# A change to a kernel

A Trainium2 kernel in Tile. Each change is traced through the code before it is run; then its result is given, and at the end why.

## The inputs

From the reference program:

~~~python
D_MODEL = 1024
BATCH = 1
SEQ = 256
DEPTH = 2
GRID_W = 64
CTX_LEN = 256
N_MIXERS = 2
N_A = (DEPTH + 1) // 2
N_B = DEPTH // 2
D_MIX = D_MODEL
CHUNK = 128
CM_GROUPS = 8
CM_GROUP_DIM = D_MIX // CM_GROUPS
SSM_GROUP = 16
SSM_GROUPS = D_MIX // SSM_GROUP
SSM_STATE = 64
PEER_HEADS = 8
PEER_KEYS = 128
PEER_EXPERTS = PEER_KEYS * PEER_KEYS
PEER_TOPK = 16
PEER_DKEY = 512
PEER_DHALF = PEER_DKEY // 2
PEER_BLOCK = 128
N_MOD = 6
EPS = 1e-6
kernel_name = "hybrid_gmlp_s5_peer_dit"
~~~

The reference program's inputs, by name, type and shape:

~~~text
x: float32 [1, 256, 1024]
c: float32 [1, 1024]
ctx: float32 [1, 256, 1024]
c_ctx: float32 [1024]
ada_w: float32 [2, 1024, 6144]
ada_b: float32 [2, 6144]
norm1_g: float32 [2, 1024]
norm2_g: float32 [2, 1024]
final_g: float32 [1024]
cm_w_in: float32 [1, 1024, 2048]
cm_ln_g: float32 [1, 1024]
cm_ln_b: float32 [1, 1024]
cm_w_s: float32 [1, 8, 128, 128]
cm_b_s: float32 [1, 8, 128]
cm_w_out: float32 [1, 1024, 1024]
ssm_w_in: float32 [1, 1024, 1024]
ssm_lam_re: float32 [1, 2, 64, 64]
ssm_lam_im: float32 [1, 2, 64, 64]
ssm_log_step: float32 [1, 2, 64]
ssm_b_re: float32 [1, 2, 64, 64, 16]
ssm_b_im: float32 [1, 2, 64, 64, 16]
ssm_c_re: float32 [1, 2, 64, 16, 64]
ssm_c_im: float32 [1, 2, 64, 16, 64]
ssm_d: float32 [1, 1024]
ssm_w_out: float32 [1, 1024, 2048]
peer_w_q: float32 [2, 1024, 4096]
peer_keys: float32 [2, 8, 2, 128, 256]
peer_u: float32 [2, 16384, 1024]
peer_v: float32 [2, 16384, 1024]
~~~

## The kernel

This version passes the check below. Parts that the changes do not touch are left out, as marked.

~~~python
import math
from contextlib import ExitStack
import concourse.bass as bass
import concourse.tile as tile
from concourse import mybir
from concourse._compat import with_exitstack
from concourse.masks import make_identity
F32 = mybir.dt.float32
F32R = mybir.dt.float32r
F16 = mybir.dt.float16
I32 = mybir.dt.int32
U32 = mybir.dt.uint32
# ... lines 13 to 15 left out
P = 128
D = 1024
KB = D // P
SEQ = 256
CTX = 256
T = SEQ + CTX
HEADS = 8
KEYS = 128
# ... lines 24 to 26 left out
GROUPS = 64
GC = 16
NST = 64
L = 8
NDENSE = 384
AHEAD0 = 64
WB = 2
# ... lines 34 to 39 left out
AHEAD1 = 48
M = SEQ // L
@with_exitstack
def tile_hybrid(ctx: ExitStack, tc: tile.TileContext, I, out, stop=None):
    nc = tc.nc
    cp = ctx.enter_context(tc.tile_pool(name="cp", bufs=1))
    ps = ctx.enter_context(tc.tile_pool(name="ps", bufs=1, space=bass.MemoryType.PSUM))
    dr = ctx.enter_context(tc.tile_pool(name="dr", bufs=1, space=bass.MemoryType.DRAM))
    banks = [list(range(8)), 0]
    def bank():
        b = banks[0][banks[1] % len(banks[0])]
        banks[1] += 1
        return ps.tile([P, 512], F32, name=f"bk{b}")
    def use_banks(*b):
        banks[0] = list(b)
    def load(dst, src):
        nc.sync.dma_start(dst, src)
    def pool(name, bufs=1, side=None):
        return tc.tile_pool(name=name, bufs=bufs, side=side, reuse_waits="tile")
    cT = cp.tile([P, KB, 2], F32, name="cT")
    load(cT, I["cc"].rearrange("(b p) t -> p b t", p=P))
    nc.scalar.activation(cT, cT, AF.Silu)
    ident = cp.tile([P, P], F32, name="ident")
    make_identity(nc, ident[:])
    ones = cp.tile([P, P], F32, name="ones")
    nc.vector.memset(ones, 1.0)
    XT = cp.tile([P, KB, T], F32, name="XT")
    ng = cp.tile([P, 5, KB], F32, name="ng")
    ab = cp.tile([P, 2, 48], F32, name="ab")
    load(ab, I["ada_b"])
    load(ng, I["norm_g"])
    def start(pl):
        load(XT[:, :, 0:SEQ], I["x"].rearrange("(b p) t -> p b t", p=P))
        for b in range(0, KB, 2):
            pos = pl.tile([P, 2, SEQ], F32, name="pos", bufs=2)
            load(pos, I["pos"][b * P:(b + 2) * P, :].rearrange("(b p) t -> p b t", p=P))
# ... lines 76 to 81 stand in the diff
        for a, n, s in ((A1, i, 8), (A2, 2 + i, 32)):
            if s <= f < s + 8:
                b = slice(f - s, f - s + nf)
                nc.vector.tensor_scalar(a[:, i, b], mod[:, i, f:f + nf, :], 1.0, None, op0=OP.add)
                nc.vector.tensor_tensor(a[:, i, b], a[:, i, b],
                                        ng[:, n, b].unsqueeze(2).to_broadcast([P, nf, 2]), op=OP.mult)
    def ada_pe(pa, f):
        pm = bank()
        for q in range(2):
            w = pa.tile([P, 4, 512], F32, name="adaw")
            load(w, I["ada_w0"][q * 512:(q + 1) * 512, f * 512:(f + 1) * 512].rearrange("(b p) f -> p b f", p=P))
            for b in range(4):
                nc.tensor.matmul(pm[0:2, :], cT[:, 4 * q + b, :], w[:, b, :], start=(q + b == 0), stop=(q + b == 4))
        row = pa.tile([2, 512], F32, name="adar")
        nc.scalar.copy(row, pm[0:2, :])
        pm = bank()
        for j in range(4):
            nc.tensor.transpose(pm[:, 2 * j:2 * j + 2], row[:, j * P:(j + 1) * P], ident[0:2, 0:2])
# ... lines 100 to 103 left out
    def ada_dve(pa, blocks):
        cB = pa.tile([P, 2, D], F32, name="cB", bufs=1)
        for t in range(2):
            load(cB[:, t], I["cr"][t:t + 1].to_broadcast([P, D]))
        nc.scalar.activation(cB, cB, AF.Silu)
        for i, f in blocks:
            w = pa.tile([P, D], F32, name="adat")
            r0 = f * P - (0 if i else 3 * D)
            load(w, I[f"ada_t{i}"][r0:r0 + P, :])
            for t in range(2):
                scr = pa.tile([P, D], F32, name="adas", bufs=1)
                nc.vector.scalar_tensor_tensor(scr, w, 1.0, cB[:, t], op0=OP.mult, op1=OP.mult,
                                               accum_out=mod[:, i, f, t:t + 1])
            if f % 8 == 7:
                m = mod[:, i, f - 7:f + 1, :]
                nc.vector.tensor_tensor(m, m, ab[:, i, f - 7:f + 1].unsqueeze(2).to_broadcast([P, 8, 2]), op=OP.add)
                scale_cols(i, f - 7, 8)
            yield
    def drain(g):
        for _ in g:
            pass
    SH1, G1, SH2, G2 = 0, 16, 24, 40
    PARTS = ((0, 0, SEQ), (1, SEQ, T))
# ... lines 127 to 134 left out
    def norm_add(pl, pm, b, t0, t1):
        sq = pl.tile([P, t1 - t0], F32, name="sq", bufs=2)
        nc.scalar.activation(sq, XT[:, b, t0:t1], AF.Square)
        nc.tensor.matmul(pm, ones, sq, start=(b == 0), stop=(b == KB - 1))
    def norm_end(pl, pm, n, r=None):
        v, y = (pl.tile([P, n], F32, name=f"{k}r") for k in "vy")
        if r is None:
            r = pl.tile([P, n], F32, name="rr")
        nc.vector.tensor_scalar(v, pm, 1.0 / D, EPS, op0=OP.mult, op1=OP.add)
        return rsqrt(v, r, y)
    def rstd(pl, t0, t1):
        pm = bank()[:, :t1 - t0]
        for b in range(KB):
            norm_add(pl, pm, b, t0, t1)
        return norm_end(pl, pm, t1 - t0)
    turn = [0]
    def split(hi, lo, src, dve=1, gps=1):
        turn[0] += 1
        nc.scalar.activation(hi, src, AF.Copy)
        e = nc.vector if turn[0] % (dve + gps) < dve else nc.gpsimd
        e.tensor_tensor(lo, src, hi.bitcast(F32), op=OP.subtract)
    def mm3(o, pairs):
        n = len(pairs)
        for i, ((ah, al), (bh, bl)) in enumerate(pairs):
            nc.tensor.matmul(o, ah, bh, start=(i == 0), stop=False)
            nc.tensor.matmul(o, ah, bl, start=False, stop=False)
            nc.tensor.matmul(o, al, bh, start=False, stop=(i == n - 1))
    def modulate(pl, r, i, a, sh, parts, keep=None):
        base, end = parts[0][1], parts[-1][2]
        for b in range(KB):
            u = pl.tile([P, end - base], F32, name="mu", bufs=2)
            for c, t0, t1, hh, hl in parts:
                x = u[:, t0 - base:t1 - base]
                bias = mod[:, i, sh + b, c:c + 1]
                nc.vector.scalar_tensor_tensor(x, XT[:, b, t0:t1], a[:, i, b, c:c + 1], r[:, t0 - base:t1 - base],
                                               op0=OP.mult, op1=OP.mult)
                nc.scalar.activation(hh[:, b], x, AF.Identity, bias=bias)
                nc.vector.scalar_tensor_tensor(hl[:, b], x, bias, hh[:, b].bitcast(F32), op0=OP.add, op1=OP.subtract)
                if keep is not None:
                    keep(b, c, t0, x, bias)
    def residual(src, i, b, gate, part, view=lambda x: x):
        c, c0, c1 = part
        nc.vector.scalar_tensor_tensor(view(XT[:, b, c0:c1]), src, mod[:, i, gate + b, c:c + 1],
                                       view(XT[:, b, c0:c1]), op0=OP.mult, op1=OP.add)
    def dump(ap):
        nc.sync.dma_start(out.rearrange("(b p) t -> p b t", p=P), ap)
    def gmlp(hh, hl, r, vpump, vdone, upump, mid, pump):
        n = T
        nj = n // P
        FC = 256
        nf = D // FC
        with ExitStack() as st:
            gw = st.enter_context(pool("gw", 2))
            pv = st.enter_context(pool("gm"))
            def weights(src, f, lo):
                w = gw.tile([P, KB, FC], F32, name="gww")
                load(w, src[:, f * FC:(f + 1) * FC].rearrange("(b p) f -> p b f", p=P))
                wh = gw.tile([P, KB, FC], F32R, name="gwh")
                wl = gw.tile([P, KB, FC], F32R, name="gwl")
# ... lines 194 to 204 left out
            def u_chunk(f):
                wh, wl = weights(I["cm_w_in"], f, (0, 1))
                for j in range(2):
                    pm = bank()
                    js = slice(j * P, (j + 1) * P)
# ... lines 210 to 235 left out
            for f in range(nf, 2 * nf):
                wh, wl = weights(I["cm_w_in"], f, (1, 2))
                for j in range(nj):
                    pm = bank()
                    js = slice(j * P, (j + 1) * P)
# ... lines 241 to 257 left out
            pg = st.enter_context(pool("gu"))
# ... lines 259 to 263 left out
            pn = ps.tile([P, 512], F32, name="bk7")
            for f in range(nf):
                wh, wl = weights(I["cm_w_out"], f, (1, 2))
                for j in range(2):
                    pm = bank()
                    js = slice(j * P, (j + 1) * P)
                    mm3(pm, [((wh[:, b, js], wl[:, b, js]), (uh[:, b], ul[:, b])) for b in range(KB)])
                    for part in PARTS:
                        residual(pm[:, part[1]:part[2]], 0, 2 * f + j, G1, part)
                    norm_add(pg, pn, 2 * f + j, 0, T)
                pump(3)
            norm_end(pg, pn, T, r)
    i128 = cp.tile([P, KEYS], F32, name="i128")
    nc.gpsimd.iota(i128, pattern=[[1, KEYS]], base=0, channel_multiplier=0,
                   allow_small_or_imprecise_dtypes=True)
    i16 = i128[:, 0:TOPK]
    iot = cp.tile([P, KEYS, 4], F16, name="iot")
    nc.vector.tensor_copy(iot, i128.unsqueeze(2).to_broadcast([P, KEYS, 4]))
# ... lines 282 to 287 left out
    def route(pr, S, gates, ids, kk, big={}):
# ... lines 289 to 292 left out
        for g in range(2):
            sv = pr.tile([P, HH, 2, TOPK], F32, name="sv")
            si = pr.tile([P, HH, 2, TOPK], U32, name="si")
            for h in range(HH):
                for k in range(2):
                    scr = pr.tile([P, KEYS], F32, name="scr")
# ... lines 299 to 319 left out
                nc.vector.tensor_tensor(oh, pf.unsqueeze(3).to_broadcast(full),
                                        i16[:, None, None, :].to_broadcast(full), op=OP.is_equal)
                nc.gpsimd.tensor_tensor(oh, oh, sf[:, :, half, :].unsqueeze(2).to_broadcast(full), op=OP.mult)
                nc.vector.tensor_reduce(kk[half][:, HH * g:HH * g + HH], oh, axis=AX.X, op=OP.add)
                yield 2.5
        if ids is not None:
            nc.vector.scalar_tensor_tensor(ids, kk[0], float(KEYS), kk[1], op0=OP.mult, op1=OP.add)
        te = pr.tile(m3, F32, name="te")
        nc.vector.tensor_tensor(te, tv, tv[:, :, 0:1].to_broadcast(m3), op=OP.subtract)
        nc.scalar.activation(te, te, AF.Exp)
        sm = pr.tile([P, HEADS], F32, name="sm")
        nc.vector.tensor_reduce(sm, te, axis=AX.X, op=OP.add)
# ... lines 332 to 348 stand in the diff
                wl = pw.tile([P, D], F32R, name="wql")
                split(wh, wl, w, *lo)
                for e in range(2):
# ... lines 352 to 361 stand in the diff
                    nc.tensor.transpose(pm[:, d * P:(d + 1) * P], wt[:, (4 * e + d) * P:(4 * e + d + 1) * P], ident)
                nc.scalar.copy(W[:, 4 * e:4 * e + 4, :], pm.rearrange("p (d m) -> p d m", d=4))
            nc.scalar.dma_start(wp_d[i][hk // 4][:, :, hk % 4 * KEYS:(hk % 4 + 1) * KEYS], W)
            yield
    def scores(i, pieces, S, done=lambda q: None, lo=(1, 2)):
        with pool(f"sc{i}", 2, side="right") as pw:
            for q in range(8):
                w = pw.tile([P, KB, 256], F32, name="wpi")
                load(w, wp_d[i][q // 2][:, :, (q % 2) * 256:(q % 2 + 1) * 256])
                wh = pw.tile([P, KB, 256], F32R, name="wph")
                wl = pw.tile([P, KB, 256], F32R, name="wpl")
                for b in range(0, KB, 2):
                    split(wh[:, b:b + 2], wl[:, b:b + 2], w[:, b:b + 2], *lo)
                for (hh, hl), s in zip(pieces, S):
                    pm = bank()
                    mm3(pm[:, :256], [((hh[:, b], hl[:, b]), (wh[:, b], wl[:, b])) for b in range(KB)])
                    nc.scalar.copy(s[:, q].rearrange("p k m -> p (k m)"), pm[:, :256])
                done(q)
    def add_back(i, acc, a0, m, p0=0):
        c = int(a0 >= SEQ)
        for q in range(2):
            pm = bank()
            for b in range(4):
                nc.tensor.transpose(pm[:, b * P:b * P + m], acc[p0:p0 + m, (4 * q + b) * P:(4 * q + b + 1) * P],
                                    ident[p0:p0 + m, p0:p0 + m])
            for b in range(4):
                residual(pm[:, b * P:b * P + m], i, 4 * q + b, G2, (c, a0, a0 + m))
    def gather_units(pg, i, hn, gates, ids, nh, finish, step=2):
        acc = pg.tile([P, D], F32, name="acc")
        dots = pg.tile([P, HEADS, TOPK], F32, name="dots")
        wts = pg.tile([P, HEADS, TOPK], F32, name="wts")
        def rows(table, h, k):
            r = pg.tile([P, D], F32, name="row", bufs=ROWS)
            tc.keep_in_program_order(nc.gpsimd.indirect_dma_start(
                out=r[:], out_offset=None, in_=I[f"peer_{table}{i}"],
                in_offset=bass.IndirectOffsetOnAxis(ap=ids[:, h, k:k + 1], axis=0)))
            return r
        for h in range(nh + 1):
            if h < nh:
                for k in range(TOPK):
                    r = rows("u", h, k)
                    scr = pg.tile([P, D], F16, name="gscr")
# ... lines 404 to 407 left out
                nc.scalar.activation(wts[:, h], dots[:, h], AF.Gelu_apprx_tanh)
# ... lines 409 to 424 left out
    def gate_units(pg, i, gates, kk, nt, g0, second):
        R = 4
        tr = pg.tile([P, 3, P], F32, name="jT", bufs=1)
        pm = bank()
# ... lines 429 to 434 left out
        gs = pg.tile([P, P], F32, name="gs", bufs=1)
# ... lines 436 to 471 left out
    def dense(pd, back_pool, i, n, hh, hl, ahead, keep, abanks, vbanks, during, between, pump,
              dve=(0, 1), vdve=(1, 1)):
        nb = (n + P - 1) // P
# ... lines 475 to 498 left out
        def back(k1):
# ... lines 500 to 515 left out
            wh = pb.tile([P, n], F32R, name="wh", bufs=WB + 1)
            wl = pb.tile([P, n], F32R, name="wl", bufs=WB + 1)
            split(wh, wl, w, 1, 0)
            first, last = k1 == 0, k1 == KEYS - 1
            for q in range(2):
# ... lines 521 to 523 left out
                for t in range(nb):
                    js = slice(t * P, min(n, (t + 1) * P))
# ... lines 526 to 553 left out
    def cmul(pool, orr, oi, ar, ai, br, bi, shape):
        t1 = pool.tile([P] + shape, F32, name=f"cm1_{shape[0]}")
        t2 = pool.tile([P] + shape, F32, name=f"cm2_{shape[0]}")
        nc.vector.tensor_tensor(t1, ar, br, op=OP.mult)
        nc.vector.tensor_tensor(t2, ai, bi, op=OP.mult)
        t3 = pool.tile([P] + shape, F32, name=f"cm3_{shape[0]}")
        t4 = pool.tile([P] + shape, F32, name=f"cm4_{shape[0]}")
        nc.vector.tensor_tensor(t3, ar, bi, op=OP.mult)
        nc.vector.tensor_tensor(t4, ai, br, op=OP.mult)
        nc.vector.tensor_sub(orr, t1, t2)
        nc.vector.tensor_add(oi, t3, t4)
    G = GROUPS
    bt_d = dr.tile([P, 2, G, P], F32, name="bt_d")
# ... lines 567 to 570 left out
    def s5_setup(pp, sm):
# ... lines 572 to 612 left out
        t1 = sm.tile([P, G], F32, name="dt1")
# ... lines 614 to 639 left out
    def s5_units(pw, cf, PB, PC, bdgs):
        sh = [P, 4, L, GC]
        def powers(o, src, pw_, sign):
            xr, xi = (src[:, r].unsqueeze(2).to_broadcast(sh) for r in range(2))
            yr, yi = (pw_[:, r].rearrange("p s g -> p g s").unsqueeze(3).to_broadcast(sh) for r in range(2))
            t = pw.tile(sh, F32, name="tp", bufs=4)
# ... lines 646 to 648 left out
            t = pw.tile(sh, F32, name="tp", bufs=4)
# ... lines 650 to 655 left out
        for q in range(16):
            gs = slice(q * 4, (q + 1) * 4)
            if q % 4 == 0:
                g16 = slice(q * 4, q * 4 + 16)
                b4 = pw.tile([P, 2, 16, GC], F32, name="b4")
                load(b4, I["s5_b"][:, :, g16].rearrange("r p g c -> p r g c"))
                c4 = pw.tile([P, 2, 16, GC], F32, name="c4")
                load(c4, I["s5_c"][:, :, g16].rearrange("r p g c -> p r g c"))
                bb = pw.tile([P, 2, 16, GC], F32, name="bb")
                fr, fi = (cf[:, r, g16].unsqueeze(2).to_broadcast([P, 16, GC]) for r in range(2))
                t = pw.tile([P, 16, GC], F32, name="tb")
# ... lines 667 to 669 left out
                t = pw.tile([P, 16, GC], F32, name="tb")
# ... lines 671 to 673 left out
            gl = slice((q % 4) * 4, (q % 4) * 4 + 4)
            Bd = pw.tile([P, 2] + sh[1:], F32, name="Bd", bufs=3)
            powers((Bd[:, 0], Bd[:, 1]), bb[:, :, gl], PB[:, :, :, gs], 1)
            BTq = pw.tile([P, 2, 4, P], F32, name="BTq", bufs=3)
            for r in range(2):
                pm = bank()
                for g in range(4):
                    nc.tensor.transpose(pm[:, g * P:(g + 1) * P], Bd[:, r, g].rearrange("p s c -> p (s c)"), ident)
                nc.scalar.copy(BTq[:, r], pm.rearrange("p (g n) -> p g n", g=4))
            nc.scalar.dma_start(bt_d[:, :, gs], BTq)
            yield
            bdg = bdgs[q % 3]
            for k, rows in enumerate((slice(0, 64), slice(64, 128), slice(0, 128))):
                nc.scalar.copy(bdg[rows, :, :, k * GC:(k + 1) * GC], bb[rows, :, gl])
            Cd = pw.tile([P, 2, 4, L + 1, GC], F32, name="Cd", bufs=3)
            nc.scalar.copy(Cd[:, 0, :, L, :], c4[:, 0, gl])
            nc.scalar.activation(Cd[:, 1, :, L, :], c4[:, 1, gl], AF.Copy, scale=-1.0)
            powers((Cd[:, 0, :, 0:L], Cd[:, 1, :, 0:L]), c4[:, :, gl], PC[:, :, :, gs], -1)
            nc.sync.dma_start(cd_d[:, :, gs], Cd[:, :, :, 0:L, :])
            wk = pw.tile([48, 4, 144], F32, name="wk", bufs=3)
            for g2 in range(2):
                pm = bank()
                for g in range(2):
                    for r in range(2):
                        nc.tensor.matmul(pm[:48, g * 144:(g + 1) * 144], bdg[:, r, 2 * g2 + g, :],
                                         Cd[:, r, 2 * g2 + g].rearrange("p s c -> p (s c)"), start=(r == 0), stop=(r == 1))
                nc.scalar.copy(wk[:, 2 * g2:2 * g2 + 2].rearrange("p g n -> p (g n)"), pm[:48, :288])
            nc.scalar.dma_start(w_d[:, gs, 0:7, :], wk[16:32, :, 16:128].rearrange("p g (j c) -> p g j c", c=GC))
# ... lines 702 to 751 stand in the diff
                cur = 0
                while n > 1:
                    n //= 2
                    k = cur % 2
                    ar, ai = pwr[:, 2 * k], pwr[:, 2 * k + 1]
                    ev = E[:, M:M + 2 * n].rearrange("p (m two) r g -> p two m r g", two=2)
# ... lines 758 to 767 stand in the diff
                    nc.gpsimd.tensor_tensor(t2, ev[:, 0, :, 1], bar, op=OP.mult)
                    nc.vector.tensor_sub(zr, zr, t1)
                    nc.vector.tensor_add(zi, zi, t2)
                    nc.vector.tensor_tensor(zr, zr, ev[:, 1, :, 0], op=OP.add)
                    nc.vector.tensor_tensor(zi, zi, ev[:, 1, :, 1], op=OP.add)
# ... lines 773 to 781 stand in the diff
                    nc.scalar.copy(HH[0:64, i], h[0:64])
# ... lines 783 to 795 stand in the diff
            with pool("s5r", 2) as pr:
                for b in range(KB):
                    gs = slice(b * 8, (b + 1) * 8)
                    Tm = pr.tile([P, 8, P], F32, name="Tm")
                    for s in range(L):
                        load(Tm[s * GC:(s + 1) * GC].rearrange("p g (j c) -> p g j c", c=GC),
                             w_d[:, gs, 7 - s:15 - s, :])
                    Cr = pr.tile([P, 2, 8, P], F32, name="Cr")
                    load(Cr, cd_d[:, :, gs].rearrange("p r g s c -> p r g (s c)"))
                    O = pr.tile([M, L, 8, GC], F32, name="O5")
                    for q in range(2):
                        pm = bank()
                        for g in range(4):
                            gl = 4 * q + g
                            gg = b * 8 + gl
                            o = pm[:M, g * P:(g + 1) * P]
                            nc.tensor.matmul(o, U8[:, gg, 0:M], Tm[:, gl, :], start=True, stop=False)
                            for r in range(2):
                                nc.tensor.matmul(o, HH[:, :, r, gg], Cr[:, r, gl, :], start=False, stop=(r == 1))
                        nc.scalar.copy(O[:, :, 4 * q:4 * q + 4, :].rearrange("p s g c -> p g s c"),
# ... lines 816 to 847 stand in the diff
        return gates, kk
    def run(*gens):
        gens = list(gens)
        while gens:
            for g in list(gens):
                try:
                    cost = next(g)
                except StopIteration:
                    gens.remove(g)
                    continue
                yield cost
    def chain(*gens):
        for g in gens:
            yield from g
    def spread(*items):
        state = [[g, n, a, b, 0] for g, n, a, b in items]
        def pump(t):
            for s in state:
                g, n, a, b, _ = s
                while s[4] < n * min((t - a) / (b - a), 1.0):
                    s[4] += next(g, None) or 1
        return pump
    def layer0():
        n = NDENSE
        low = ExitStack()
        p1 = low.enter_context(pool("h1", side="right"))
        hh1 = p1.tile([P, KB, T], F32R, name="hh1")
        hl1 = p1.tile([P, KB, T], F32R, name="hl1")
        tail = ExitStack()
        s5p = tail.enter_context(pool("s5p", side="right"))
        with pool("ada0", 3) as pa, pool("n1") as pn:
            ada_pe(pa, 0)
            with pool("s5s", side="right") as sm:
                tabs = s5_setup(s5p, sm)
            tables = s5_units(tail.enter_context(pool("s5w", 2, side="right")), *tabs)
            def go(k):
                for _ in range(k):
                    next(tables, None)
            ada_pe(pa, 1)
            start(pn)
            go(2)
            ada_pe(pa, 2)
            go(2)
            r = rstd(pn, 0, T)
            ada_pe(pa, 3)
            modulate(pn, r, 0, A1, SH1, [(c, t0, t1, hh1[:, :, t0:t1], hl1[:, :, t0:t1]) for c, t0, t1 in PARTS])
            ada_pe(pa, 4)
            ada_pe(pa, 5)
            go(12)
        late = ExitStack()
        units = []
        ada = []
        def vdone():
            drain(tables)
            tail.close()
            units.append(wprime_units(tail.enter_context(pool("wp0", 2, side="right")), 0, (1, 0)))
        def mid():
            drain(units[0])
            tail.close()
# ... lines 907 to 913 stand in the diff
        use_banks(*range(8))
        late.close()
        if stop == "gmlp":
            return
        with pool("hx") as ph, pool("hold", side="right") as pk, ExitStack() as hold:
            hh = ph.tile([P, KB, n], F32R, name="hxh")
            hl = ph.tile([P, KB, n], F32R, name="hxl")
            gk = [routes(ph, j) for j in range(4)]
            hn = pk.tile([P, D], F32, name="hn")
            ids = pk.tile([P, HEADS, TOPK], I32, name="ids")
            pg = hold.enter_context(pool("gth", side="right"))
            scr = ExitStack()
            pS = scr.enter_context(pool("S", side="right"))
            S = [pS.tile([P, HEADS, 2, KEYS], F32, name=f"S{j}") for j in range(3)]
            pr = scr.enter_context(pool("rt0", side="right"))
            s3 = ExitStack()
            S.append(s3.enter_context(pool("S3", side="right")).tile([P, HEADS, 2, KEYS], F32, name="S3"))
            with pool("hc") as pc:
                ch = pc.tile([P, KB, P], F32R, name="hch")
                cl = pc.tile([P, KB, P], F32R, name="hcl")
                with pool("n2", side="right") as pn:
                    pmn = [None]
                    def keep(b, c, t0, x, bias):
                        if t0 != n:
                            return
                        u = pn.tile([P, P], F32, name="ku", bufs=2)
                        nc.scalar.activation(u, x, AF.Identity, bias=bias)
                        if b % 4 == 0:
                            pmn[0] = bank()
                        nc.tensor.transpose(pmn[0][:, (b % 4) * P:(b % 4 + 1) * P], u, ident)
                        if b % 4 == 3:
                            nc.scalar.copy(hn[:, (b - 3) * P:(b + 1) * P], pmn[0])
                    modulate(pn, r2, 0, A2, SH2,
                             [(0, 0, SEQ, hh[:, :, 0:SEQ], hl[:, :, 0:SEQ]),
                              (1, SEQ, n, hh[:, :, SEQ:n], hl[:, :, SEQ:n]), (1, n, T, ch, cl)], keep)
                cut = [(hh[:, :, j * P:(j + 1) * P], hl[:, :, j * P:(j + 1) * P]) for j in range(3)] + [(ch, cl)]
                rt = [route(pr, S[j], gk[j][0], ids if j == 3 else None, gk[j][1]) for j in range(4)]
                scores(0, cut, S, lambda q: [next(rt[3]) for _ in range(3)] if q in (4, 6) else None)
            drain(rt[3])
            s3.close()
            gathers = gather_units(pg, 0, hn, gk[3][0], ids, HEADS, lambda acc: add_back(0, acc, n, P))
            pt = scr.enter_context(pool("gt0", 2, side="right"))
            ga = [gate_units(pt, 0, gk[j][0], gk[j][1], P, j * P // GT, nc.vector if j == 2 else nc.gpsimd) for j in range(3)]
            work = chain(rt[0], run(rt[1], ga[0]), run(rt[2], ga[1]), ga[2])
            with pool("de0", 2) as pd, ExitStack() as rs:
                early = EARLY0
                first = spread((work, 250, 0, 1), (gathers, early, 0, 1))
                rest = []
                def during(k):
                    first((k + 1) / (AHEAD0 - 6))
                def between():
                    drain(work)
                    scr.close()
                    pa = rs.enter_context(pool("ada1", 2, side="right"))
                    ada = ada_dve(pa, [(0, f) for f in range(40, 48)] + [(1, f) for f in range(16)])
                    cut = (AHEAD0 - KEEP0) / (2 * KEYS - AHEAD0)
                    rest.append(spread((gathers, MID0, 0.0, cut), (gathers, 128 - early - MID0, cut, 0.97), (ada, 24, cut, 0.9)))
                    use_banks(1)
                    rs.callback(lambda: [drain(gathers), drain(ada)])
                use_banks(2, 3, 4, 5, 6, 7)
                dense(pd, lambda: rs.enter_context(pool("db0", 2, side="right")), 0, n, hh, hl, AHEAD0, KEEP0, (0, 1), (2, 3, 4, 5, 6, 7),
# ... lines 975 to 997 stand in the diff
            cut = [(hh[:, :, j * P:(j + 1) * P], hl[:, :, j * P:(j + 1) * P]) for j in range(2)]
            pr = scr.enter_context(pool("rt1", 1, side="right"))
            rt = [route(pr, S[j], gk[j][0], None, gk[j][1]) for j in range(2)]
            scores(1, cut, S, lambda q: [next(rt[0]) for _ in range(3)] if q in (4, 6) else None)
            pt = scr.enter_context(pool("gt1", 2, side="right"))
            ga = [gate_units(pt, 1, gk[j][0], gk[j][1], P, j * P // GT, nc.vector if j == 1 else nc.gpsimd) for j in range(2)]
            work = chain(rt[0], run(rt[1], ga[0]), ga[1])
            with pool("de1", 2) as pd:
                units = spread((work, 160, 0, 1))
                def during(k):
                    units((k + 1) / (AHEAD1 - 6))
                def between():
                    drain(work)
                    scr.close()
                use_banks(2, 3, 4, 5, 6, 7)
                dense(pd, lambda: pd, 1, n, hh, hl, AHEAD1, 8, (0, 1), (4, 5, 6, 7), during, between, lambda t: None)
                use_banks(*range(8))
    layer0()
    if stop in ("gmlp", "peer0"):
        return dump(XT)
    layer1()
    if stop == "s5":
        return dump(XT)
    with pool("fin") as pf:
        r = rstd(pf, 0, SEQ)
        y = pf.tile([P, KB, SEQ], F32, name="yout")
        for b in range(KB):
            nc.vector.scalar_tensor_tensor(y[:, b], XT[:, b, 0:SEQ], ng[:, 4, b:b + 1], r, op0=OP.mult, op1=OP.mult)
        nc.sync.dma_start(out.rearrange("(b p) t -> p b t", p=P), y)
def _pos_embed():
    import numpy as np
    half = D // 2
# ... lines 1030 to 1033 left out
    r = np.repeat(np.arange(SEQ // 64, dtype=np.float32), 64)
    c = np.tile(np.arange(64, dtype=np.float32), SEQ // 64)
    return np.concatenate([one(r), one(c)], axis=-1).astype(np.float32)
def _layout(v):
# ... lines 1038 to 1040 left out
    cols = lambda a: a.reshape(-1, P).T
    a = {
        "x": c(v["x"][0].T), "ctx": c(v["ctx"][0].T), "pos": c(_pos_embed().T),
        "cc": c(np.stack([v["c"][0], v["c_ctx"]], axis=1)),
        "cr": c(np.stack([v["c"][0], v["c_ctx"]])),
        "ada_w0": c(v["ada_w"][0][:, :3 * D]), "ada_t0": c(v["ada_w"][0][:, 3 * D:].T), "ada_t1": c(v["ada_w"][1].T),
# ... lines 1047 to 1051 left out
        "ssm_w_in": c(v["ssm_w_in"][0]), "ssm_w_out": c(v["ssm_w_out"][0]), "ssm_d": c(cols(v["ssm_d"][0])),
        "lam": c(np.stack([v["ssm_lam_re"][0], v["ssm_lam_im"][0]]).transpose(0, 1, 3, 2).reshape(2, P, GROUPS)),
        "log_step": c(v["ssm_log_step"][0]),
        "s5_b": c(np.stack([v["ssm_b_re"][0], v["ssm_b_im"][0]]).transpose(0, 1, 3, 2, 4).reshape(2, P, GROUPS, GC)),
        "s5_c": c(np.stack([v["ssm_c_re"][0], v["ssm_c_im"][0]]).transpose(0, 1, 4, 2, 3).reshape(2, P, GROUPS, GC)),
# ... lines 1057 to 1060 left out
    for i in range(2):
        a[f"peer_ut{i}"] = c(v["peer_u"][i].reshape(KEYS, KEYS, KB, P).transpose(0, 3, 2, 1))
        a[f"peer_v{i}"] = c(v["peer_v"][i])
    return a
def kernel(**inputs):
# ... lines 1066 to 1072 left out
    I = {n: nc.dram_tensor(n, a.shape, _mybir.dt.from_np(a.dtype), kind="ExternalInput").ap()
         for n, a in arrays.items()}
    out = nc.dram_tensor("out", (D, SEQ), F32, kind="ExternalOutput").ap()
# ... lines 1076 to 1079 left out
~~~

## The check

Each version is built for the chip and then run in the instruction-level simulator with its race detector on. The run must end, and the outputs must be finite and agree with the reference within bounds. A version can fail by a data race, a semaphore race, a deadlock, NaN or inf, wrong values, a read of memory that it has not written, or a refusal by the build. The simulator fills memory that was never written with NaN and refuses most reads of bytes that still belong to an earlier tile. Tile gives a tile its slot at its first write; tiles of one tag take their slots in the order in which the code first writes them, while other ready work may be reordered; a deadlock over slots is found when the kernel is built.

## Change 1, to the kernel above

~~~diff
--- before.py
+++ after.py
@@ -76,6 +76,7 @@
             nc.vector.tensor_add(XT[:, b:b + 2, 0:SEQ], XT[:, b:b + 2, 0:SEQ], pos)
         load(XT[:, :, SEQ:T], I["ctx"].rearrange("(b p) t -> p b t", p=P))
     mod = cp.tile([P, 2, 48, 2], F32, name="mod")
+    r2 = cp.tile([P, T], F32, name="r2")
     A1 = cp.tile([P, 2, KB, 2], F32, name="A1")
     A2 = cp.tile([P, 2, KB, 2], F32, name="A2")
     def scale_cols(i, f, nf):
@@ -332,17 +333,17 @@
         nc.vector.reciprocal(sm, sm)
         nc.vector.tensor_tensor(gates, te, sm.unsqueeze(2).to_broadcast(m3), op=OP.mult)
     wp_d = [[dr.tile([P, KB, 512], F32, name=f"wp{i}_{q}") for q in range(4)] for i in range(2)]
-    def wprime_units(pw, i, lo=(1, 1)):
+    def wprime_units(pw, i, lo=(1, 1), nb=2):
         for hk in range(2 * HEADS):
             h, k = hk // 2, hk % 2
-            kT = pw.tile([P, 2, KEYS], F32, name="kT")
+            kT = pw.tile([P, 2, KEYS], F32, name="kT", bufs=nb)
             load(kT, I["peer_keys"][i, h, k].rearrange("(b p) m -> p b m", p=P))
-            kh = pw.tile([P, 2, KEYS], F32R, name="kh")
-            kl = pw.tile([P, 2, KEYS], F32R, name="kl")
+            kh = pw.tile([P, 2, KEYS], F32R, name="kh", bufs=nb)
+            kl = pw.tile([P, 2, KEYS], F32R, name="kl", bufs=nb)
             split(kh, kl, kT, 1, 0)
             pms = [bank() for _ in range(2)]
             for b in range(2):
-                w = pw.tile([P, D], F32, name="wqT", bufs=3)
+                w = pw.tile([P, D], F32, name="wqT", bufs=nb + 1)
                 r0 = h * 512 + k * 256 + b * P
                 load(w, I["peer_w_q"][i, r0:r0 + P, :])
                 wh = pw.tile([P, D], F32R, name="wqh")
@@ -352,10 +353,10 @@
                     es = slice(e * 512, (e + 1) * 512)
                     for n, (x, y) in enumerate(((kh, wh), (kh, wl), (kl, wh))):
                         nc.tensor.matmul(pms[e], x[:, b], y[:, es], start=(b + n == 0), stop=(b + n == 3))
-            wt = pw.tile([P, D], F32, name="wt")
+            wt = pw.tile([P, D], F32, name="wt", bufs=nb)
             nc.scalar.copy(wt[:, 0:512], pms[0])
             nc.vector.tensor_copy(wt[:, 512:1024], pms[1])
-            W = pw.tile([P, KB, KEYS], F32, name="wpo")
+            W = pw.tile([P, KB, KEYS], F32, name="wpo", bufs=nb)
             for e in range(2):
                 pm = bank()
                 for d in range(4):
@@ -702,50 +703,57 @@
             nc.scalar.dma_start(w_d[:, gs, 7, :], wk[32:48, :, 128:144])
             nc.scalar.dma_start(w_d[:, gs, 8:15, :], wk[0:16, :, 0:112].rearrange("p g (j c) -> p g j c", c=GC))
             yield
-    def s5():
+    def s5(r2, mid, late):
         NC_ = M + CTX // L
-        u_d = dr.tile([D, L, NC_], F32, name="u_d")
-        with pool("s5m") as pm_, pool("s5x", 2) as px:
-            uT = pm_.tile([P, KB, L, NC_], F32, name="uT5")
+        uy_d = dr.tile([KB, 8, GC, L, NC_], F32, name="u_d")
+        right = ExitStack()
+        pe = right.enter_context(pool("s5e", side="right"))
+        E = pe.tile([P, NC_, 2, G], F32, name="E5")
+        with pool("s5m") as pm_:
+            uX = pm_.tile([P, KB, L, M], F32, name="uX")
+            U8 = pm_.tile([P, G, NC_], F32, name="U8")
+            def injections(b, px):
+                gs = slice(b * 8, (b + 1) * 8)
+                for r in range(2):
+                    BT = px.tile([P, 8, P], F32, name="BT")
+                    load(BT, bt_d[:, r, gs])
+                    pm = bank()
+                    for g in range(8):
+                        nc.tensor.matmul(pm[:, g * 64:(g + 1) * 64], BT[:, g, :], U8[:, b * 8 + g, :],
+                                         start=True, stop=True)
+                    pv = pm.rearrange("p (g m) -> p m g", g=8)
+                    nc.scalar.copy(E[0:64, :, r, gs], pv[0:64])
+                    nc.vector.tensor_copy(E[64:128, 0:M, r, gs], pv[64:128, M - 1::-1])
+                    nc.vector.tensor_copy(E[64:128, M:NC_, r, gs], pv[64:128, NC_ - 1:M - 1:-1])
             with pool("s5h") as ph:
                 hh = ph.tile([P, KB, T], F32R, name="hT5h")
                 hl = ph.tile([P, KB, T], F32R, name="hT5l")
-                r = rstd(ph, 0, T)
-                modulate(ph, r, 1, A1, SH1, [(c, t0, t1, hh[:, :, t0:t1], hl[:, :, t0:t1]) for c, t0, t1 in PARTS])
-                for f in range(4):
-                    w = px.tile([P, KB, 256], F32, name="s5w")
-                    load(w, I["ssm_w_in"][:, f * 256:(f + 1) * 256].rearrange("(b p) f -> p b f", p=P))
-                    wh = px.tile([P, KB, 256], F32R, name="s5wh")
-                    wl = px.tile([P, KB, 256], F32R, name="s5wl")
-                    for q in range(2):
-                        split(wh[:, 4 * q:4 * q + 4], wl[:, 4 * q:4 * q + 4], w[:, 4 * q:4 * q + 4])
-                    for j in range(2):
+                with pool("s5n") as pn:
+                    r = rstd(pn, 0, T)
+                    modulate(pn, r, 1, A1, SH1, [(c, t0, t1, hh[:, :, t0:t1], hl[:, :, t0:t1]) for c, t0, t1 in PARTS])
+                with pool("s5x", 2) as px:
+                    for b in range(KB):
+                        w = px.tile([P, KB, P], F32, name="s5w")
+                        load(w, I["ssm_w_in"][:, b * P:(b + 1) * P].rearrange("(b p) f -> p b f", p=P))
+                        wh = px.tile([P, KB, P], F32R, name="s5wh")
+                        wl = px.tile([P, KB, P], F32R, name="s5wl")
+                        for q in range(2):
+                            split(wh[:, 4 * q:4 * q + 4], wl[:, 4 * q:4 * q + 4], w[:, 4 * q:4 * q + 4])
                         pm = bank()
-                        js = slice(j * P, (j + 1) * P)
-                        mm3(pm, [((wh[:, b, js], wl[:, b, js]), (hh[:, b], hl[:, b])) for b in range(KB)])
-                        nc.scalar.copy(uT[:, 2 * f + j].rearrange("p s m -> p m s"),
-                                       pm.rearrange("p (m s) -> p m s", s=L))
-            nc.sync.dma_start(u_d.rearrange("(b p) s m -> p b s m", p=P), uT)
+                        mm3(pm, [((wh[:, k], wl[:, k]), (hh[:, k], hl[:, k])) for k in range(KB)])
+                        uT = px.tile([P, L, NC_], F32, name="uT5")
+                        nc.scalar.copy(uT.rearrange("p s m -> p m s"), pm.rearrange("p (m s) -> p m s", s=L))
+                        nc.scalar.dma_start(uy_d[b].rearrange("g c s m -> (g c) s m"), uT)
+                        nc.vector.tensor_copy(uX[:, b], uT[:, :, 0:M])
+                        for s in range(L):
+                            load(U8[s * GC:(s + 1) * GC, b * 8:(b + 1) * 8, :], uy_d[b, :, :, s, :].rearrange("g c m -> c g m"))
+                        if b >= 2:
+                            injections(b - 2, px)
+                    for b in (KB - 2, KB - 1):
+                        injections(b, px)
             HH = pm_.tile([P, M, 2, G], F32, name="HH")
-            U8 = pm_.tile([P, G, NC_], F32, name="U8")
-            for s in range(L):
-                load(U8[s * GC:(s + 1) * GC], u_d[:, s, :].rearrange("(g c) m -> c g m", c=GC))
-            with pool("s5e") as pe:
-                E = pe.tile([P, NC_, 2, G], F32, name="E5")
-                for r in range(2):
-                    for q in range(8):
-                        BT = px.tile([P, 8, P], F32, name="BT")
-                        load(BT, bt_d[:, r, q * 8:(q + 1) * 8])
-                        pm = bank()
-                        for g in range(8):
-                            nc.tensor.matmul(pm[:, g * 64:(g + 1) * 64], BT[:, g, :], U8[:, q * 8 + g, :],
-                                             start=True, stop=True)
-                        pv = pm.rearrange("p (g m) -> p m g", g=8)
-                        gs = slice(q * 8, (q + 1) * 8)
-                        nc.scalar.copy(E[0:64, :, r, gs], pv[0:64])
-                        nc.vector.tensor_copy(E[64:128, 0:M, r, gs], pv[64:128, M - 1::-1])
-                        nc.vector.tensor_copy(E[64:128, M:NC_, r, gs], pv[64:128, NC_ - 1:M - 1:-1])
-                pwr = pe.tile([P, 6, G], F32, name="pwr")
+            with pool("s5t") as pt:
+                pwr = pt.tile([P, 6, G], F32, name="pwr")
                 nc.vector.tensor_copy(pwr[:, 0], a8r)
                 nc.vector.tensor_copy(pwr[:, 1], a8s[:, 1])
                 n = CTX // L
@@ -758,10 +766,10 @@
                     sh = [P, n, G]
                     bar = ar[:, None, :].to_broadcast(sh)
                     bai = ai[:, None, :].to_broadcast(sh)
-                    zr = pe.tile([P, n, G], F32, name="zr", tag="zr")
-                    zi = pe.tile([P, n, G], F32, name="zi", tag="zi")
-                    t1 = pe.tile([P, n, G], F32, name="zt", tag="zt")
-                    t2 = pe.tile([P, n, G], F32, name="zu", tag="zu")
+                    zr = pt.tile([P, n, G], F32, name="zr", tag="zr")
+                    zi = pt.tile([P, n, G], F32, name="zi", tag="zi")
+                    t1 = pt.tile([P, n, G], F32, name="zt", tag="zt")
+                    t2 = pt.tile([P, n, G], F32, name="zu", tag="zu")
                     nc.vector.tensor_tensor(zr, ev[:, 0, :, 0], bar, op=OP.mult)
                     nc.gpsimd.tensor_tensor(t1, ev[:, 0, :, 1], bai, op=OP.mult)
                     nc.vector.tensor_tensor(zi, ev[:, 0, :, 0], bai, op=OP.mult)
@@ -773,9 +781,9 @@
                     nc.vector.tensor_copy(E[:, M:M + n, 0], zr)
                     nc.vector.tensor_copy(E[:, M:M + n, 1], zi)
                     if n > 1:
-                        cmul(pe, pwr[:, 2 - 2 * k], pwr[:, 3 - 2 * k], ar, ai, ar, ai, [G])
+                        cmul(pt, pwr[:, 2 - 2 * k], pwr[:, 3 - 2 * k], ar, ai, ar, ai, [G])
                     cur += 1
-                h = px.tile([P, 2, G], F32, name="hst")
+                h = pt.tile([P, 2, G], F32, name="hst", bufs=3)
                 nc.vector.tensor_copy(h, E[:, M])
                 a8b = a8r[:, None, :].to_broadcast([P, 2, G])
                 for i in range(M):
@@ -783,13 +791,16 @@
                     nc.scalar.copy(HH[64:128, M - 1 - i], h[64:128])
                     if i == M - 1:
                         break
-                    t1 = px.tile([P, 2, G], F32, name="ht1")
-                    t2 = px.tile([P, 2, G], F32, name="ht2")
+                    t1 = pt.tile([P, 2, G], F32, name="ht1", bufs=2)
+                    t2 = pt.tile([P, 2, G], F32, name="ht2", bufs=2)
                     nc.vector.tensor_tensor(t2, h[:, ::-1, :], a8s, op=OP.mult)
                     nc.vector.tensor_tensor(t1, h, a8b, op=OP.mult)
                     nc.vector.tensor_add(t1, t1, E[:, i])
-                    h = px.tile([P, 2, G], F32, name="hst")
+                    h = pt.tile([P, 2, G], F32, name="hst", bufs=3)
                     nc.vector.tensor_add(h, t1, t2)
+            right.close()
+            mid()
+            po = right.enter_context(pool("s5o", 2, side="right"))
             yT = pm_.tile([P, KB, L, M], F32, name="yT")
             dsk = pm_.tile([P, KB], F32, name="dsk")
             load(dsk, I["ssm_d"])
@@ -816,32 +827,37 @@
                                        pm[:M, :].rearrange("p (g s c) -> p g s c", g=4, s=L))
                     pm = bank()
                     for s in range(L):
-                        nc.tensor.matmul(pm[:, s * M:(s + 1) * M], O[:, s].rearrange("p g c -> p (g c)"), ident[:M, :M], start=True, stop=True)
-                    nc.vector.scalar_tensor_tensor(yT[:, b], uT[:, b, :, 0:M], dsk[:, b:b + 1],
+                        nc.tensor.transpose(pm[:, s * M:(s + 1) * M], O[:, s].rearrange("p g c -> p (g c)"), ident[:M, :M])
+                    nc.vector.scalar_tensor_tensor(yT[:, b], uX[:, b], dsk[:, b:b + 1],
                                                    pm[:, 0:SEQ].rearrange("p (s m) -> p s m", s=L),
                                                    op0=OP.mult, op1=OP.add)
-            nc.scalar.activation(yT, yT, AF.Gelu_apprx_tanh)
+                    late()
+            yh = po.tile([P, KB, SEQ], F32R, name="yh", bufs=1)
+            yl = po.tile([P, KB, SEQ], F32R, name="yl", bufs=1)
             yf = yT.rearrange("p b s m -> p b (s m)")
-            with pool("s5o", 2) as po:
-                yh = po.tile([P, KB, SEQ], F32R, name="yh", bufs=1)
-                yl = po.tile([P, KB, SEQ], F32R, name="yl", bufs=1)
-                for q in range(2):
-                    split(yh[:, 4 * q:4 * q + 4], yl[:, 4 * q:4 * q + 4], yf[:, 4 * q:4 * q + 4], 1, 0)
-                for fb in range(KB):
-                    pv = bank()
-                    pg = bank()
-                    for o, c0 in ((pv, 0), (pg, D)):
-                        w = po.tile([P, KB, P], F32, name="wo")
-                        load(w, I["ssm_w_out"][:, c0 + fb * P:c0 + (fb + 1) * P].rearrange("(b p) f -> p b f", p=P))
-                        wh = po.tile([P, KB, P], F32R, name="woh")
-                        wl = po.tile([P, KB, P], F32R, name="wol")
-                        split(wh, wl, w)
-                        mm3(o[:, :SEQ], [((wh[:, b], wl[:, b]), (yh[:, b], yl[:, b])) for b in range(KB)])
-                    sg = po.tile([P, SEQ], F32, name="sg")
-                    nc.scalar.activation(sg, pg[:, :SEQ], AF.Sigmoid)
-                    nc.vector.tensor_mul(sg, sg, pv[:, :SEQ])
-                    residual(sg.rearrange("p (s m) -> p s m", s=L), 1, fb, G1, PARTS[0],
-                             lambda x: x.rearrange("p (m s) -> p s m", s=L))
+            for b in range(KB):
+                nc.scalar.activation(yf[:, b], yf[:, b], AF.Gelu_apprx_tanh)
+                split(yh[:, b], yl[:, b], yf[:, b], 1, 0)
+            pn = ps.tile([P, 512], F32, name="bk7")
+            for fb in range(KB):
+                pv = bank()
+                pg = bank()
+                for o, c0 in ((pv, 0), (pg, D)):
+                    w = po.tile([P, KB, P], F32, name="wo")
+                    load(w, I["ssm_w_out"][:, c0 + fb * P:c0 + (fb + 1) * P].rearrange("(b p) f -> p b f", p=P))
+                    wh = po.tile([P, KB, P], F32R, name="woh")
+                    wl = po.tile([P, KB, P], F32R, name="wol")
+                    split(wh, wl, w, 1, 2)
+                    mm3(o[:, :SEQ], [((wh[:, b], wl[:, b]), (yh[:, b], yl[:, b])) for b in range(KB)])
+                sg = po.tile([P, SEQ], F32, name="sg")
+                nc.scalar.activation(sg, pg[:, :SEQ], AF.Sigmoid)
+                nc.vector.tensor_mul(sg, sg, pv[:, :SEQ])
+                residual(sg.rearrange("p (s m) -> p s m", s=L), 1, fb, G1, PARTS[0],
+                         lambda x: x.rearrange("p (m s) -> p s m", s=L))
+                norm_add(po, pn[:, 0:SEQ], fb, 0, SEQ)
+                late()
+            norm_end(po, pn[:, 0:SEQ], SEQ, r2[:, 0:SEQ])
+        right.close()
     def routes(pl, c):
         gates = pl.tile([P, HEADS, TOPK], F32, name=f"gates{c}")
         kk = [pl.tile([P, HEADS, TOPK], F32, name=f"k{h}{c}") for h in range(2)]
@@ -907,7 +923,6 @@
             low.close()
             ada.append(ada_dve(late.enter_context(pool("adb0", 2, side="right")), [(0, f) for f in range(24, 40)]))
         use_banks(*range(7))
-        r2 = cp.tile([P, T], F32, name="r2")
         gmlp(hh1, hl1, r2, lambda: go(4), vdone, lambda: [next(units[0], None) for _ in range(4)], mid,
              lambda k: [next(ada[0], None) for _ in range(k)])
         drain(ada[0])
@@ -975,23 +990,27 @@
                       during, between, lambda t: rest[0](t))
             use_banks(*range(8))
     def layer1():
-        with pool("wp1", 2) as wp, pool("adb1", 2, side="right") as pa:
-            ada = ada_dve(pa, [(1, f) for f in range(16, 48)])
-            for _ in wprime_units(wp, 1):
-                next(ada)
-                next(ada)
-            drain(ada)
-        s5()
+        n = SEQ
+        ws = ExitStack()
+        units = wprime_units(ws.enter_context(pool("wp1", 2, side="right")), 1, nb=1)
+        late = ExitStack()
+        ada = []
+        def mid():
+            drain(units)
+            ws.close()
+            ada.append(ada_dve(late.enter_context(pool("adb1", 2, side="right")), [(1, f) for f in range(16, 40)]))
+        use_banks(*range(7))
+        s5(r2, mid, lambda: [next(ada[0], None) for _ in range(2)])
+        late.close()
+        use_banks(*range(8))
         if stop == "s5":
             return
-        n = SEQ
         with pool("hx1") as ph:
             hh = ph.tile([P, KB, n], F32R, name="hxh")
             hl = ph.tile([P, KB, n], F32R, name="hxl")
             gk = [routes(ph, j) for j in range(2)]
             with pool("n3") as pn:
-                r = rstd(pn, 0, n)
-                modulate(pn, r, 1, A2, SH2, [(0, 0, n, hh, hl)])
+                modulate(pn, r2, 1, A2, SH2, [(0, 0, n, hh, hl)])
             scr = ExitStack()
             pS = scr.enter_context(pool("S1", side="right"))
             S = [pS.tile([P, HEADS, 2, KEYS], F32, name=f"S{j}") for j in range(2)]
~~~

### Trace

1. The hunks in order.
   - `r2` [P, T] moves to `cp`, ahead of its old creation in `layer0`.
   - `wprime_units` gains `nb`, which sets `bufs` of kT, kh, kl, wqT, wt and wpo.
   - `s5` is rewritten. It has a right-side pool `s5e` for E, plus uX and U8 in `s5m`, per-block input projection, DRAM tile `uy_d` [8, 8, 16, 8, 64], `injections` two blocks late, scan scratch in `s5t`, callbacks `mid` and `late`, `transpose` in place of an identity matmul, a per-block Gelu and split, and the row norm in `bk7` with the result in `r2`.
   - `gmlp`'s caller drops its own `r2`.
   - `layer1` makes `wp1` a right-side pool with nb=1, runs `ada_dve` over `range(16, 40)` from `mid`, and modulates with `r2`.

2. Is `r2` written before each read? In layer 0, `norm_end(pg, pn, T, r)` writes it in `gmlp`, and `modulate(pn, r2, 0, ...)` reads it. In layer 1, `norm_end(po, pn[:, 0:SEQ], SEQ, r2[:, 0:SEQ])` writes columns 0–255, and `modulate(pn, r2, 1, A2, SH2, [(0, 0, n, hh, hl)])` with n=256 reads exactly those. Closed.

3. Are the right-side pools nested properly? `wp1` opens first, then `s5e`. `right.close()` drops `s5e`, and `mid()` drains the units, closes `wp1` and opens `adb1`. Then `s5o` opens on top. At the end `right.close()` drops `s5o`, then `late.close()` drops `adb1`. The order is last in, first out throughout.

4. Does nb=1 lock up? For each hk, kT, kh and kl are read by that hk's matmuls, and the next hk writes them later in code order. wqT has two slots for b = 0, 1. `pms` holds two banks of seven, and `pm` takes a third and a fourth. The last reader of each single slot belongs to the same hk, so no tile waits on a later one of its own tag.

5. Does the space fit at the widest point, in bytes per partition?
   - `cp` printed: XT 16384, r2 2048, ident and ones 1024, i128 512, iot 1024, mod 768, ab 384, ng 160, A1 and A2 256, cT 64, giving 22624, plus roughly 768 for a8 tables whose lines are left out.
   - `s5m`: uX 8192, U8 16384, HH 16384, yT 8192, dsk 32, giving 49184 if all are counted at once.
   - `s5h` is 32768. `s5x` is 2·(3·4096 + 2048 + 4096) = 36864.
   - E is 64·2·64·4 = 32768.
   - `wp1` is 3072 + 8192 + 16384 + 4096 + 4096 = 35840.
   - The sum is about 210816. The Trainium skill's SBUF page gives about 208 KiB usable, which is 212992. It fits by about 2 KiB on the printed lines. The unseen `cp` tiles leave a small doubt.

6. Are the new S5 shapes and indices right? For b=0, `pm` [128, 512] is viewed as (m s) with 64·8, and uT [128, 8, 64] receives it. `uy_d[0]` "g c s m -> (g c) s m" is [128, 8, 64]. The load for s=0 fills U8 partitions 0–15, groups 0–7, from [16, 8, 64]. Block 4 fills groups 32–39, and block 7 fills 56–63. `injections` runs b=0..5 inside the loop and 6, 7 after it, so every E group is written. The DRAM tile belongs to a Tile pool, so the write and the eight reads are tracked. uX takes uT columns 0–31, the ones `yT` used before. Closed.

7. Is the transpose legal? The input `O[:, s]` is [32, 128], the identity is [32, 32] and the output is [128, 32] at column s·32, all fp32. The result is the same as `in.T @ identity`. Eight slices fill columns 0–255, which are what `pm[:, 0:SEQ]` reads. Transposes clear bits in the bank, but nothing accumulates there.

8. Does `pn` in `bk7` collide with rotation? `use_banks(*range(7))` keeps `bank()` on 0–6, so the accumulation over fb 0..7 has bank 7 alone. `norm_add` starts at fb=0 and stops at 7. Each reads `XT[:, fb, 0:SEQ]` after `residual` in code order. Closed.

9. Are the modulation columns of layer 1 written before they are read? Columns (1, 0..15) come from `ada1` in `dense` of layer 0, where the blocks are `(0, 40..47)` and `(1, 0..15)`. The old `layer1` covered `(1, 16..47)`. The new list is `[(1, f) for f in range(16, 40)]`, 24 blocks. `late()` is called 8 times in the b loop and 8 times in the fb loop, each with two `next` calls, 32 in all.
   - After the first 8 calls blocks 16–31 are done, so G1 = 16..23 is ready before the first `residual(..., G1, ...)`.
   - fb=0 runs 32, 33; fb=1 runs 34, 35; fb=2 runs 36, 37; fb=3 runs 38, 39. The last satisfies `f % 8 == 7`, so `scale_cols(1, 32, 8)` sets A2.
   - fb=4..7 call `next(ada[0], None)` on a finished generator and do nothing.
   So SH2 (24..31) and A2 (32..39) are in place, but 40..47 of layer 1 are not.

10. Who else could write `mod[:, 1, 40:48, :]`? `ada_pe` takes `ada_w0`, which is only layer 0's first 3·D columns. `adb0` covers (0, 24..39), and `ada1` is listed in step 9. In layer 1 the second `dense` is passed `lambda t: None` as its pump, and its `during` and `between` hold only `work`. No memset of `mod` stands by its creation. These eight columns have no writer.

11. Who reads them? `SH1, G1, SH2, G2 = 0, 16, 24, 40`. `add_back` calls `residual(pm[...], i, 4 * q + b, G2, ...)`, which takes `mod[:, i, gate + b, c:c + 1]`, that is, columns 40..47. `dense(pd, lambda: pd, 1, ...)` must return its experts' sum to XT through this gate; its closing lines are left out, but `add_back` is the only printed gate for that residual. `mod` has a name of its own in single-buffered `cp`, which opens first and stays open, so no earlier tile owned those bytes. They hold the NaN fill. `XT = src · NaN + XT` is NaN, and the final norm and `yout` carry it to the output.

12. Weighing: steps 2–8 close, with the space margin the only thin one. The gate columns 40..47 of layer 1 are unwritten on every schedule and are consumed in the last residual. The bytes are merely unwritten, not another tile's, so the forecast is that the run meets them as NaN, rather than as a refused read. The second possibility is that they are reported as unwritten memory.

Verdict before the run: it produces NaN or inf (chance of passing: 4 in 100).

### Result

The version read memory that it had not written, or went out of bounds.

~~~text
RuntimeError: Attempt to read data for sbuf tensor mod_78 (id: 12) accessed memory that's uninitialized
~~~

## Trying a fix

Steps 9 to 11 found this fault: `mod_78` in the message is the tile `mod`, and its unwritten columns are 40 to 47 of layer 1. The list `range(16, 40)` set it off; it needs its eight G2 blocks back, for which the 32 scheduled `next` calls already have room.

~~~diff
--- before.py
+++ after.py
@@ -999,5 +999,5 @@
             drain(units)
             ws.close()
-            ada.append(ada_dve(late.enter_context(pool("adb1", 2, side="right")), [(1, f) for f in range(16, 40)]))
+            ada.append(ada_dve(late.enter_context(pool("adb1", 2, side="right")), [(1, f) for f in range(16, 48)]))
         use_banks(*range(7))
         s5(r2, mid, lambda: [next(ada[0], None) for _ in range(2)])
~~~

Sixteen `late()` calls with two `next` calls each run exactly 32 blocks, 16 to 47. Block 47 adds its bias before its yield, so columns 40 to 47 are complete before `late.close()`, and the gate reads written data. No tile or pool is added, so space stays as built. The remaining risk is a wrong value or race after the old stopping point, which the first fault could have hidden; it weighs little. Chance of passing: 92 in 100.

The patched version passed the check.

The run confirms that 32 blocks in the same 16 `late()` calls write what the failing read needed; the patched version was not run on a chip. The patch cures the fault: the bytes are now written. It takes back the shortening from 32 to 24 blocks, so `fb` = 4..7 now do work where their calls did nothing. It adds no pool.

## Why change 1 failed

The rule comes from the message and the stated check: most reads, the gate's read of `mod` among them, need an earlier write. `mod` is a single-buffered `cp` tile, and its unwritten bytes are refused at the first read. In the kernel before the change, `range(16, 48)` with its `drain(ada)` before `s5()` protected the gate.

A chip would be harmed: by the code, the gate would multiply by whatever SBUF held (not run).

The trace in hindsight. The cause was forecast correctly; the outcome was not, though step 12's second possibility, unwritten memory, named it. Steps 9 and 10 decided it.

Step 11 is false in "`XT = src · NaN + XT` is NaN, and the final norm and `yout` carry it to the output": the simulator stopped at the read, so no NaN reached XT. Step 12 is false in "the run meets them as NaN, rather than as a refused read": it was a refused read.

Step 5's sum recounts to 210816. The build reached simulation, which settles its space doubt and bears out step 4's claim that nb=1 does not lock up. Step 4 is false in "kT, kh and kl are read by that hk's matmuls": kT is read by `split(kh, kl, kT, 1, 0)`, and the matmuls take only kh and kl. Its conclusion stands, since that reader too belongs to the same hk. Step 1 is false in "moves to `cp`": the old `r2 = cp.tile([P, T], F32, name="r2")` in `layer0` was already a `cp` tile, and only the place of its creation moved. Step 11's gate in layer 1 rested on left-out `dense` lines; the pass after the columns were written agrees with it. Step 10 did not see the left-out lines of `ada_pe`; its six printed calls cover layer 0 blocks 0..23 by the weight slice.

To carry over. When a change shortens or moves a generator that fills a table in blocks, list every block index, its writer and its reader by offset (here `G2 = 40` plus 0..7), and confirm that any part of the dropped range that is still read has another writer before its first read.
